# A change to a kernel

A Trainium2 kernel in raw Bass. Each change is traced through the code before it is run; then its result is given, and at the end why.

## The inputs

From the reference program:

~~~python
D_MODEL = 2048
BATCH = 1
SEQ = 512
DEPTH = 1
CHUNK = 64
EPS = 1e-6
SSM_WIDTH = D_MODEL // 4
SSM_GROUP = 16
SSM_GROUPS = SSM_WIDTH // SSM_GROUP
SSM_STATE = 64
MLSTM_WIDTH = D_MODEL - SSM_WIDTH
MLSTM_HEADS = 4
MLSTM_HEAD_DIM = MLSTM_WIDTH // MLSTM_HEADS
CONV_WIDTH = 4
PEER_HEADS = 8
PEER_QUERY_DIM = 256
PEER_NKEYS = 128
PEER_TOPK = 16
PEER_EXPERTS = PEER_NKEYS * PEER_NKEYS
PEER_TOKEN_BLOCK = 128
IN_SPLITS = (SSM_WIDTH, MLSTM_WIDTH, MLSTM_WIDTH, MLSTM_HEADS, MLSTM_HEADS, D_MODEL, D_MODEL)
IN_WIDTH = sum(IN_SPLITS)
IN_OFFSETS = tuple(int(o) for o in np.cumsum(IN_SPLITS)[:-1])
kernel_name = 'hybrid_s5_mlstm_peer_block'
~~~

The reference program's inputs, by name, type and shape:

~~~text
x: float32 [1, 512, 2048]
norm1_g: float32 [1, 2048]
w_in: float32 [1, 2048, 7688]
lam_re: float32 [1, 32, 64]
lam_im: float32 [1, 32, 64]
log_dt: float32 [1, 32]
b_re: float32 [1, 32, 64, 16]
b_im: float32 [1, 32, 64, 16]
c_re: float32 [1, 32, 16, 64]
c_im: float32 [1, 32, 16, 64]
d_skip: float32 [1, 512]
w_glu: float32 [1, 512, 4096]
conv_w: float32 [1, 4, 1536]
conv_b: float32 [1, 1536]
w_q: float32 [1, 4, 384, 384]
w_k: float32 [1, 4, 384, 384]
w_v: float32 [1, 4, 384, 384]
b_i: float32 [1, 4]
b_f: float32 [1, 4]
mh_gain: float32 [1, 1536]
mlstm_skip: float32 [1, 1536]
w_mlstm_out: float32 [1, 1536, 2048]
w_out: float32 [1, 2048, 2048]
norm2_g: float32 [1, 2048]
w_query: float32 [1, 2048, 2048]
key1: float32 [1, 8, 128, 128]
key2: float32 [1, 8, 128, 128]
expert_u: float32 [1, 16384, 2048]
expert_v: float32 [1, 16384, 2048]
norm_f_g: float32 [2048]
~~~

## The kernel

This version passes the check below. Parts that the changes do not touch are left out, as marked.

~~~python
from contextlib import ExitStack
import numpy as np
import concourse.bass as bass
from concourse import mybir
ALU = mybir.AluOpType
ACT = mybir.ActivationFunctionType
AX_X = mybir.AxisListType.X
F32 = mybir.dt.float32
F32R = mybir.dt.float32r
I32 = mybir.dt.int32
U32 = mybir.dt.uint32
P = 128
T = 512
D = 2048
KC = D // P
SSM_W, ML_W, HEADS, HD = 512, 1536, 4, 384
SC, MC, HC = SSM_W // P, ML_W // P, HD // P
TB = T // P
STATE, GROUP, GROUPS = 64, 16, 32
PH, NKEY, TOPK = 8, 128, 16
EPS = 1e-6
UNIT = 2048
U_SSM, U_XM, U_Z, U_GA, U_GB = 0, 4, 16, 28, 44
U_GLU, U_QKV, U_YB, U_WO = 60, 68, 76, 92
U_HEAD = 108
U_FILL = U_HEAD + 6 * PH
U_GATE = U_FILL + 4
U_LAST = U_GATE + 32
U_DOWN = U_LAST + 4
GROUPS_E = 32
N_FILL, N_GATE, N_LAST = 4 * PH, 4 * PH + 4, 4 * PH + 36
EARLY = (N_LAST + 4) // 4
U_PAIR = U_DOWN + 4 * (EARLY - 1)
N_STREAM = U_PAIR + 8 * (GROUPS_E - EARLY) + 4
O_GLU, O_QKV, O_YB, O_WO, O_UP = 60, 92, 132, 148, 164
V_G1, V_G2, V_GF, V_DSKIP, V_CW, V_CB, V_GAIN, V_SKIP = 0, 16, 32, 48, 52, 100, 112, 124
V_LRE, V_LIM, V_LDT, V_BI, V_BF, N_VEC = 136, 152, 168, 184, 185, 186
LOG2E, LN2_HI, LN2_LO = 1.4426950408889634, 0.693359375, -2.12194440e-4
ROUND = 12582912.0
HALF_PI = (1.5703125, 4.837512969970703125e-4, 7.54978995489188216e-8)
NEG_BIG = -3.0e38
S5_STEPS, ML_STEPS, PK_STEPS, PICK_STEPS = 164, 27, 67, 64
def build(nc, a, out_d):
    ctx = ExitStack()
    with ctx:
        base = (nc.sbuf_base + 63) // 64 * 64
        room = nc.sbuf_usable_end - base
        def S(name, shape, dt, kb):
            size = 4 * int(np.prod(shape[1:]))
            assert kb * 1024 + size <= room, (name, kb * 1024 + size, room)
            return nc.alloc_sbuf_tensor_at(name, shape, dt, offset=base + int(kb * 1024))
        def sem(name):
            return ctx.enter_context(nc.semaphore(name))
# ... lines 54 to 101 left out
        k_lo = S("k_lo", [P, HC, T], F32R, 114)
        v_hi = S("v_hi", [P, TB, HD], F32R, 120)
        v_lo = S("v_lo", [P, TB, HD], F32R, 126)
        p_hi = S("p_hi", [P, TB, T], F32R, 132)
        p_lo = S("p_lo", [P, TB, T], F32R, 140)
# ... lines 107 to 115 left out
        ex = S("ex", [P, 2, T], F32, 188)
        hh = S("hh", [P, HC, T], F32, 192)
        rd = S("rd", [P, T], F32, 198)
        gcol = S("gcol", [P, TB], F32, 200)
        mg_hi = S("mg_hi", [P, KC, T], F32R, 96)
# ... lines 121 to 133 left out
        tw = S("tw", [P, 256], F32, 196)
        v12 = S("v12", [P, 2, TB, TOPK], F32, 197)
        i12u = S("i12u", [P, 2, TB, TOPK], U32, 197.5)
        i12 = S("i12", [P, 2, TB, TOPK], F32, 198)
        cand = S("cand", [P, TB, TOPK, TOPK], F32, 88)
        eq = S("eq", [P, TB * TOPK, TOPK], F32, 92)
        tv = S("tv", [P, TB, TOPK], F32, 198.5)
        pos = S("pos", [P, TB, TOPK], U32, 198.75)
        ab_u = S("ab_u", [P, 2, TB, TOPK], U32, 199)
        ab = S("ab", [P, 2, TB, TOPK], F32, 199.5)
        ge = S("ge", [P, TB, TOPK], F32, 200)
        gz = S("gz", [P, 2, TB], F32, 200.25)
        slot = S("slot", [P, 3, TB, PH, TOPK], F32, 176)
        sgl = S("sgl", [P, 2, T], F32, 192)
        slot_t = S("slot_t", [P, 2, T], F32, 82)
        gate_hi = S("gate_hi", [P, T], F32R, 80)
        gate_lo = S("gate_lo", [P, T], F32, 86)
        hot_i = S("hot_i", [P, 2, 8, P], F32R, 48)
        hot_j = S("hot_j", [P, 2, 8, P], F32, 56)
        hot_jh = S("hot_jh", [P, 2, 8, P], F32R, 64)
        hot_jl = S("hot_jl", [P, 2, 8, P], F32R, 72)
        gst = S("gst", [P, 2, P, 32], F32, 160)
        gl = S("gl", [P, 2, T], F32, 196)
        gg = S("gg", [P, 2, 16, P], F32, 80)
        act_hi = S("act_hi", [P, 2, 4, T], F32R, 160)
        act_lo = S("act_lo", [P, 2, 4, T], F32R, 176)
        fin = S("fin", [P, 2, T], F32, 96)
        def bank(name):
            return ctx.enter_context(nc.psum_tensor(name, [P, T], F32))
        mm = [bank("mm0"), bank("mm1")]
        sb_ = [bank("sc0"), bank("sc1")]
        dn, st = bank("dn"), bank("st")
        pv = [bank("pv0"), bank("pv1")]
        vo = [pv[0], pv[1], sb_[0], sb_[1]]
        hsq = (ex[:, 0, :], ex[:, 1, :], pf[:, 0, :])
        eqs = (eq[:], cand[:].rearrange("p b k a -> p (b k) a"))
        spill = nc.dram_tensor("spill", (56, P, T), F32).ap()
        ya_d = nc.dram_tensor("ya_d", (KC, P, T), F32).ap()
        gates_d = nc.dram_tensor("gates_d", (3, HEADS, T), F32).ap()
        h2_d = nc.dram_tensor("h2_d", (P, KC, T), F32).ap()
        up_d = nc.dram_tensor("up_d", (4 * EARLY, P, T), F32).ap()
        g_d = nc.dram_tensor("g_d", (16, P, P, 32), F32).ap()
        raw_in = [sem("raw_in0"), sem("raw_in1")]
        hi_done, lo_done = sem("hi_done"), sem("lo_done")
        proj_done, proj_free = sem("proj_done"), sem("proj_free")
        vec_in, x_in = sem("vec_in"), [sem(f"x_in{i}") for i in range(4)]
        wif_in, craw_in = sem("wif_in"), sem("craw_in")
        const_done, onesr_done = sem("const_done"), sem("onesr_done")
        sq_done, ssq_done, rt_done, rs_done = sem("sq_done"), sem("ssq_done"), sem("rt_done"), sem("rs_done")
        xn_done, ahi_done, alo_done = sem("xn_done"), sem("ahi_done"), sem("alo_done")
        stage_out = [sem("stage_out0"), sem("stage_out1")]
        if_done, ge_sem, gates_done, gates_out = sem("if_done"), sem("ge_sem"), sem("gates_done"), sem("gates_out")
        coef_done, chunk_done, bc_in = sem("coef_done"), sem("chunk_done"), sem("bc_in")
        bu_done, bus_done, tab_done, rot_done = sem("bu_done"), sem("bus_done"), sem("tab_done"), sem("rot_done")
        prot_done, scan_done, out_r_done, out_i_done = sem("prot_done"), sem("scan_done"), sem("out_r_done"), sem("out_i_done")
        cm_done, yp_done, yg_done, yhi_done, ylo_done = sem("cm_done"), sem("yp_done"), sem("yg_done"), sem("yhi_done"), sem("ylo_done")
        sg_done, ya_done = sem("sg_done"), sem("ya_done")
        sa_in, ya_out = [sem("sa_in0"), sem("sa_in1")], [sem("ya_out0"), sem("ya_out1")]
        xm_in, sz_in, bcst_in = sem("xm_in"), sem("sz_in"), sem("bcst_in")
        cv_done, silu_done, xchi_done, xclo_done = sem("cv_done"), sem("silu_done"), sem("xchi_done"), sem("xclo_done")
        xmhi_done, xmlo_done = sem("xmhi_done"), sem("xmlo_done")
        qkv_hi_done = sem("qkv_hi_done")
        s_done, en_done, ex_done = sem("s_done"), sem("en_done"), sem("ex_done")
        pf_done, phi_done, plo_done = sem("pf_done"), sem("phi_done"), sem("plo_done")
        den_done, pv_done, pv_free, hz_done = sem("den_done"), sem("pv_done"), sem("pv_free"), sem("hz_done")
        mu_done, hc_done, hsq_done, var_done = sem("mu_done"), sem("hc_done"), sem("hsq_done"), sem("var_done")
        std_done, xs_done, hf_done, hfhi_done, hflo_done = sem("std_done"), sem("xs_done"), sem("hf_done"), sem("hfhi_done"), sem("hflo_done")
        yl_in = [sem("yl_in0"), sem("yl_in1")]
# ... lines 202 to 223 left out
        def _(sp):
            for i in range(4):
                sp.dma_start(x[:, 4 * i:4 * i + 4, :], a["xT"][:, 4 * i:4 * i + 4, :]).then_inc(x_in[i], 16)
            for k in range(2):
                sp.dma_start(raw[:, k, :], a["stream"][k]).then_inc(raw_in[k], 16)
            with sp.Fori(1, N_STREAM // 2) as m:
                for k in range(2):
                    sp.wait_ge(hi_done, 2 * m + k - 1)
                    sp.wait_ge(lo_done, 2 * m + k - 1)
                    sp.dma_start(raw[:, k, :], a["stream"][2 * m + k]).then_inc(raw_in[k], 16)
        @block.gpsimd
        def _(pool):
            n = [0]
            def step(ins):
                n[0] += 1
                ins.then_inc(pool_step, 1)
                pool.wait_ge(pool_step, n[0])
# ... lines 241 to 293 left out
            def conv_lo(h, c):
                pool.wait_ge(xchi_done, 3 * h + c + 1)
                pool.tensor_tensor(xc_lo[:, 3 * h + c, :], xcf[:, c % 2, :],
                                   xc_hi[:, 3 * h + c, :].bitcast(F32), ALU.subtract).then_inc(xclo_done, 1)
            for c in range(HC):
                conv_lo(0, c)
            def glu_block(p, b):
                pool.wait_ge(proj_free, O_GLU + 4 * p + 2 * b + 2)
                pool.wait_ge(sa_in[b], 16 * p + 16)
                pool.tensor_tensor(vt[:, b, :], vt[:, b, :], sa[:, b, :], ALU.mult).then_inc(ya_done, 1)
                pool.wait_ge(ya_done, 2 * p + b + 1)
                pool.dma_start(ya_d[2 * p + b], vt[:, b, :]).then_inc(ya_out[b], 16)
# ... lines 306 to 313 left out
            def z_gate(h):
                pool.wait_ge(sz_in, 16 * h + 16)
                for c in range(HC):
                    pool.wait_ge(pv_free, 3 * h + c + 1)
                    pool.tensor_tensor(hh[:, c, :], hh[:, c, :], sz[:, c, :], ALU.mult).then_inc(hz_done, 1)
            def skips(h):
                for c in range(HC):
                    if c >= 2:
                        pool.wait_ge(hf_done, 3 * h + c - 1)
                    pool.tensor_tensor(xcf[:, c % 2, :], xc_hi[:, 3 * h + c, :].bitcast(F32),
                                       xc_lo[:, 3 * h + c, :].bitcast(F32), ALU.add).then_inc(xs_done, 1)
            def key_unit_lo(h):
                m = U_QKV // 2 + h
                pool.wait_ge(lo_done, 2 * m + 1)
                pool.wait_ge(hi_done, 2 * m + 2)
                pool.tensor_tensor(wlo[:, 1, :], raw[:, 1, :], whi[:, 1, :].bitcast(F32), ALU.subtract)\
                    .then_inc(lo_done, 1)
            def xm_low(h):
                for c in range(HC):
                    pool.wait_ge(xmhi_done, 3 * h + c + 1)
                    pool.tensor_tensor(xm_lo[:, c, :], xmr[:, c, :], xm_hi[:, c, :].bitcast(F32), ALU.subtract)\
                        .then_inc(xmlo_done, 1)
            def head(h, first, last):
# ... lines 337 to 342 left out
                pool.wait_ge(en_done, 4 * h)
                pool.wait_ge(pv_free, 3 * h)
                pool.dma_start(m_bc[:], gates_d[1, h].partition_broadcast(P)).then_inc(bcst_in, 16)
                pool.dma_start(em_bc[:], gates_d[2, h].partition_broadcast(P)).then_inc(bcst_in, 16)
# ... lines 347 to 353 left out
                if not first:
                    pool.wait_ge(xclo_done, 3 * h + (3 if last else 6))
                    skips(h - 1)
                if not last:
# ... lines 358 to 387 left out
            def next_lo(m, k):
                nm, nk = (m, 1) if k == 0 else (m + 1, 0)
                pool.wait_ge(hi_done, 2 * nm + nk + 1)
                pool.tensor_tensor(wlo[:, nk, :], raw[:, nk, :], whi[:, nk, :].bitcast(F32), ALU.subtract)\
                    .then_inc(lo_done, 1)
            def indices(hd):
                for r in range(2):
                    pool.wait_ge(eq_done, 2 * hd + r + 1)
                    for tb in range(TB):
                        e = eqs[r][:, tb * TOPK:(tb + 1) * TOPK, :]
                        last = pool.tensor_tensor(
                            e, e, i12[:, r, tb, :].unsqueeze(1).to_broadcast([P, TOPK, TOPK]), ALU.mult)
                    last.then_inc(eqm_done, 1)
            def head_lo(hd, units):
                for n in units:
                    next_lo(U_HEAD // 2 + 3 * hd + n // 2, n % 2)
# ... lines 404 to 414 left out
            def hot_low(n, b):
                pool.wait_ge(hotj_done, n + 1)
                pool.tensor_tensor(hot_jl[:, b, :, :], hot_j[:, b, :, :],
                                   lo_cols[:, n, :].unsqueeze(2).to_broadcast([P, 8, P]), ALU.mult)\
                    .then_inc(hotl_done, 1)
# ... lines 420 to 459 left out
        def _(act):
            def met():
                act.wait_ge(const_done, 4)
            def split_hi(m, k, free=None):
                act.wait_ge(raw_in[k], 16 * m + 16)
                if free is not None:
                    act.wait_ge(*free)
                act.activation(whi[:, k, :], raw[:, k, :], ACT.Copy).then_inc(hi_done, 1)
            def next_hi(m, k, free):
                nm, nk = (m, 1) if k == 0 else (m + 1, 0)
                split_hi(nm, nk, free)
            def squares(r, src):
                for d in range(KC):
                    if 16 * r + d >= 2:
                        act.wait_ge(ssq_done, 16 * r + d - 1)
                    if r == 0 and d % 4 == 0:
                        act.wait_ge(x_in[d // 4], 16)
                    act.activation(sq[:, d % 2, :], src[:, d, :], ACT.Square).then_inc(sq_done, 1)
                act.wait_ge(ms_done, r + 1)
                act.activation(rs[:], ms[:], ACT.Sqrt).then_inc(rt_done, 1)
# ... lines 480 to 491 left out
            def spilled(m, k, func):
                next_hi(m, k, (proj_done, 2 * m + k))
                act.wait_ge(proj_done, 2 * m + k + 1)
                act.wait_ge(stage_out[k], 16 * (m - U_XM // 2))
                act.activation(stage[:, k, :], mm[k][:], func).then_inc(proj_free, 1)
                act.wait_ge(proj_free, 2 * m + k + 1)
                act.dma_start(spill[2 * m + k - U_XM], stage[:, k, :]).then_inc(stage_out[k], 16)
# ... lines 499 to 526 left out
            def conv_high(h, c):
                act.wait_ge(cv_done, 3 * h + c + 1)
                if c == 2:
                    act.wait_ge(xclo_done, 3 * h + 1)
                act.activation(xcf[:, c % 2, :], cv[:, c % 2, :], ACT.Silu).then_inc(silu_done, 1)
                met()
                act.wait_ge(silu_done, 3 * h + c + 1)
                act.activation(xc_hi[:, 3 * h + c, :], xcf[:, c % 2, :], ACT.Copy).then_inc(xchi_done, 1)
# ... lines 535 to 540 left out
            with act.Fori(0, 4) as q:
                for k in range(2):
                    next_hi(U_GLU // 2 + q, k, (proj_done, O_GLU + 8 * q + 4 * k))
                    for b in range(2):
                        act.wait_ge(proj_done, O_GLU + 8 * q + 4 * k + 2 * b + 2)
                        act.wait_ge(proj_free, O_GLU + 8 * q + 4 * k + 2 * b - 2)
                        act.activation(sgt[:, b, :], (mm, pv)[b][1][:], ACT.Sigmoid).then_inc(sg_done, 1)
            def xm_high(h):
                act.wait_ge(xm_in, 16 * h + 16)
                for c in range(HC):
                    act.activation(xm_hi[:, c, :], xmr[:, c, :], ACT.Copy).then_inc(xmhi_done, 1)
            def tail_squares(h):
                for c in range(HC):
                    act.wait_ge(hc_done, 3 * h + c + 1)
                    act.activation(hsq[c], hh[:, c, :], ACT.Square).then_inc(hsq_done, 1)
            def tail_root(h):
                act.wait_ge(msd_done, h + 1)
                act.activation(rs[:], cv[:, 0, :], ACT.Sqrt).then_inc(std_done, 1)
            def tail_high(h):
                for c in range(HC):
                    met()
                    act.wait_ge(hf_done, 3 * h + c + 1)
                    act.activation(xc_hi[:, 3 * h + c, :], hh[:, c, :], ACT.Copy).then_inc(hfhi_done, 1)
            def head(h, first, last):
                def qkv(j):
                    act.wait_ge(proj_done, O_QKV + 10 * h + j + 1)
                    src, scale = mm[j % 2][:], HD ** -0.5 if 3 <= j < 6 else 1.0
                    dst = q_hi[:, j, :] if j < 3 else k_hi[:, j - 3, :] if j < 6 else v_hi[:, j - 6, :]
                    act.activation(dst, src if j < 6 else src[:, 0:HD], ACT.Copy, scale=scale).then_inc(qkv_hi_done, 1)
                def weights(s):
                    act.wait_ge(en_done, 4 * h + s + 1)
                    act.activation(ex[:, s % 2, 0:T - P * s], ex[:, s % 2, 0:T - P * s], ACT.Exp).then_inc(ex_done, 1)
                def weighted_high(s):
                    act.wait_ge(pf_done, 4 * h + s + 1)
                    act.activation(p_hi[:, s, P * s:T], pf[:, s % 2, 0:T - P * s], ACT.Copy).then_inc(phi_done, 1)
# ... lines 576 to 638 left out
            def stored_up(half, k):
                n = 2 * half + k
                act.wait_ge(proj_done, O_UP + n + 1)
                act.wait_ge(up_out[k], 16 * half)
                act.activation(sgl[:, k, :], mm[k][:], ACT.Gelu_apprx_tanh).then_inc(proj_free, 1)
                act.wait_ge(proj_free, O_UP + n + 1)
                act.dma_start(up_d[n], sgl[:, k, :]).then_inc(up_out[k], 16)
            def queries(hd):
                m = U_HEAD // 2 + 3 * hd
                for k in range(2):
                    next_hi(m, k, (proj_done, O_UP + 4 * hd) if k == 0 else (qp_done, 2 * hd + 1))
                    act.wait_ge(qp_done, 2 * hd + k + 1)
                    act.wait_ge(sco_done, 2 * hd)
                    act.activation(qq_hi[:, k, :], pv[k][:], ACT.Copy).then_inc(qhi_done, 1)
            def ups(hd):
                m = U_HEAD // 2 + 3 * hd
                for jj in range(4):
                    next_hi(m + 1 + jj // 2, jj % 2,
                            (qp_done, 2 * hd + 2) if jj == 0 else (proj_done, O_UP + 4 * hd + jj))
                    stored_up(2 * hd + jj // 2, jj % 2)
            def softmax_exp(hd):
                act.wait_ge(gsub_done, hd + 1)
                act.activation(ge[:], ge[:], ACT.Exp).then_inc(gexp_done, 1)
# ... lines 662 to 694 left out
            def act_high(g, par, jj):
                act.activation(act_hi[:, par, jj, :], gl[:, jj % 2, :], ACT.Copy).then_inc(acthi_done, 1)
# ... lines 697 to 732 left out
        def _(dve):
            n = [0]
            def step(ins):
                n[0] += 1
                ins.then_inc(dve_step, 1)
                dve.wait_ge(dve_step, n[0])
            def stepper(s, at):
                k = [0]
                def one(ins, wait=True, apart=False):
                    k[0] += 1
                    ins.then_inc(s, 1)
                    if wait:
                        dve.wait_ge(s, at + k[0])
                    if apart:
                        carrier()
                return one, k
            def carrier():
                dve.sem_inc(waited, 1)
            def split_lo(m, k):
                dve.wait_ge(hi_done, 2 * m + k + 1)
                dve.tensor_tensor(wlo[:, k, :], raw[:, k, :], whi[:, k, :].bitcast(F32), ALU.subtract)\
                    .then_inc(lo_done, 1)
            def next_lo(m, k):
                nm, nk = (m, 1) if k == 0 else (m + 1, 0)
                split_lo(nm, nk)
            def newton(one, y, ms_, tmp):
                one(dve.tensor_tensor(tmp, y, y, ALU.mult))
                one(dve.tensor_tensor(tmp, tmp, ms_, ALU.mult))
                one(dve.tensor_scalar(tmp, tmp, -0.5, 1.5, ALU.mult, ALU.add))
                one(dve.tensor_tensor(y, y, tmp, ALU.mult))
            def norm_scale(r):
                dve.wait_ge(ssq_done, KC * (r + 1))
                dve.tensor_scalar(ms[:], st[:], 1.0 / D, EPS, ALU.mult, ALU.add).then_inc(ms_done, 1)
                dve.wait_ge(rt_done, r + 1)
                step(dve.reciprocal(rs[:], rs[:]))
                dve.wait_ge(ms_done, r + 1)
                newton(step, rs[:], ms[:], nt[:])
            def cols(v0, nv):
                return vec[:, v0:v0 + nv].rearrange("p (d o) -> p d o", o=1)
            dve.wait_ge(vec_in, 16)
            norm_scale(0)
            def xn(d):
                dve.scalar_tensor_tensor(x[:, d, :], x[:, d, :], cols(V_G1, KC)[:, d, :], rs[:],
                                         ALU.mult, ALU.mult).then_inc(xn_done, 1)
            def xlo(d):
                dve.wait_ge(ahi_done, d + 1)
                dve.tensor_tensor(hn_lo[:, d, :], x[:, d, :], hn_hi[:, d, :].bitcast(F32), ALU.subtract)\
                    .then_inc(alo_done, 1)
# ... lines 781 to 788 left out
            C = {}
            def col(name):
                if name not in C:
                    C[name] = len(C)
                return cw[:, C[name], :]
            def ts(o, i, s1, s2, o1, o2=None):
                step(dve.tensor_scalar(o, i, s1, s2, o1, o2) if o2 is not None else
                     dve.tensor_scalar(o, i, s1, None, o1))
            def tt(o, i, j, op):
                step(dve.tensor_tensor(o, i, j, op))
            def stt(o, i, s, j, o1, o2):
                step(dve.scalar_tensor_tensor(o, i, s, j, o1, o2))
            radius = col("radius")
            def exp_of(o, i):
                xx, nn, rr, qq = col("xx"), col("nn"), col("rr"), col("qq")
                ts(xx, i, -88.02, 89.0, ALU.max, ALU.min)
                ts(nn, xx, LOG2E, ROUND, ALU.mult, ALU.add)
                ts(nn, nn, -ROUND, None, ALU.add)
                stt(rr, nn, -LN2_HI, xx, ALU.mult, ALU.add)
                stt(rr, nn, -LN2_LO, rr, ALU.mult, ALU.add)
                ts(qq, rr, 1.0 / 5040, None, ALU.mult)
                for c in (1.0 / 720, 1.0 / 120, 1.0 / 24, 1.0 / 6, 0.5, 1.0):
                    stt(qq, qq, c, rr, ALU.add, ALU.mult)
                ts(xx.bitcast(I32), nn, 127.0, 8388608.0, ALU.add, ALU.mult)
                stt(o, qq, 1.0, xx, ALU.add, ALU.mult)
# ... lines 814 to 891 left out
            go, gm, g5 = (gout[0:HEADS, i, :] for i in range(3))
            ts(gi, pv[0][0:HEADS, :], vec[0:HEADS, V_BI:V_BI + 1], None, ALU.add)
            ts(gf, pv[0][32:32 + HEADS, :], vec[32:32 + HEADS, V_BF:V_BF + 1], None, ALU.add)
            dve.scalar_tensor_tensor(g1, gf, -1.0, gf, ALU.mult, ALU.max).then_inc(ge_sem, 1)
            with dve.Fori(U_Z // 2, U_GA // 2 - 1) as m:
# ... lines 897 to 917 left out
            with dve.Fori(0, SC) as c:
                one, count = stepper(s5_step, S5_STEPS * c)
                dve.wait_ge(chunk_done, c + 1)
                for k in range(4):
                    m = U_GA // 2 + 4 * c + k
                    next_lo(m, 0)
                    dve.wait_ge(out_i_done, 4 * c + k - 1 if k else 4 * c)
                    tc_, ts_ = tab[:, k % 2, 0, :], tab[:, k % 2, 1, :]
                    one(dve.memset(tc_[:, 0:1], 1.0), wait=False)
                    one(dve.memset(ts_[:, 0:1], 0.0))
                    for lv in range(9):
# ... lines 929 to 936 left out
                        if lv < 8:
                            one(ins)
                        else:
                            ins.then_inc(tab_done, 1)
                    dve.wait_ge(tab_done, 4 * c + k + 1)
# ... lines 942 to 964 left out
            def conv(one, h, c):
                dve.wait_ge(silu_done, 3 * h + 1 if c == 2 else 3 * h)
                o, i = cv[:, c % 2, :], xmr[:, c, :]
                tap = [cols(V_CW + MC * j, MC)[:, 3 * h + c, :] for j in range(4)]
                one(dve.tensor_scalar(o, i, tap[3], cols(V_CB, MC)[:, 3 * h + c, :], ALU.mult, ALU.add))
                for lag in (1, 2, 3):
                    ins = dve.scalar_tensor_tensor(o[:, lag:T], i[:, 0:T - lag], tap[3 - lag], o[:, lag:T],
                                                   ALU.mult, ALU.add)
                    if lag < 3:
                        one(ins)
                    else:
                        ins.then_inc(cv_done, 1)
            dve.wait_ge(xm_in, 16)
            for c in range(HC):
                conv(step, 0, c)
            with dve.Fori(0, 4) as q:
                for k in range(2):
                    next_lo(U_GLU // 2 + q, k)
                    for b in range(2):
                        f = 4 * q + 2 * k + b
                        dve.wait_ge(sg_done, f + 1)
                        dve.wait_ge(ya_out[b], 16 * (2 * q + k))
                        dve.tensor_tensor(vt[:, b, :], (mm, pv)[b][0][:], sgt[:, b, :], ALU.mult).then_inc(proj_free, 2)
            def centre(h):
                dve.wait_ge(mu_done, h + 1)
                for c in range(HC):
                    dve.scalar_tensor_tensor(hh[:, c, :], st[:], -1.0 / HD, hh[:, c, :], ALU.mult, ALU.add)\
                        .then_inc(hc_done, 1)
            def variance(h, conv_after):
                dve.wait_ge(var_done, h + 1)
                if conv_after:
                    dve.wait_ge(silu_done, 3 * h + 8)
                dve.tensor_scalar(cv[:, 0, :], dn[:], 1.0 / HD, EPS, ALU.mult, ALU.add).then_inc(msd_done, 1)
            def scale(one, h):
                dve.wait_ge(std_done, h + 1)
                one(dve.reciprocal(rs[:], rs[:]))
                newton(one, rs[:], cv[:, 0, :], cv[:, 1, :])
            def finish(one, h):
                for c in range(HC):
                    one(dve.tensor_tensor(hh[:, c, :], hh[:, c, :], rs[:], ALU.mult), wait=False)
                    dve.wait_ge(xs_done, 3 * h + c + 1)
                    one(dve.tensor_scalar(xcf[:, c % 2, :], xcf[:, c % 2, :], cols(V_SKIP, MC)[:, 3 * h + c, :], None,
                                          ALU.mult))
                    dve.scalar_tensor_tensor(hh[:, c, :], hh[:, c, :], cols(V_GAIN, MC)[:, 3 * h + c, :],
                                             xcf[:, c % 2, :], ALU.mult, ALU.add).then_inc(hf_done, 1)
                for c in range(HC):
                    dve.wait_ge(hfhi_done, 3 * h + c + 1)
                    dve.tensor_tensor(xc_lo[:, 3 * h + c, :], hh[:, c, :], xc_hi[:, 3 * h + c, :].bitcast(F32),
                                      ALU.subtract).then_inc(hflo_done, 1)
            def head(one, h, first, last):
                def qkv(j):
                    dve.wait_ge(qkv_hi_done, 10 * h + j + 1)
                    src = mm[j % 2]
                    if j < 3:
                        ins = dve.tensor_tensor(q_lo[:, j, :], src[:], q_hi[:, j, :].bitcast(F32), ALU.subtract)
                    elif j < 6:
                        ins = dve.scalar_tensor_tensor(k_lo[:, j - 3, :], src[:], HD ** -0.5,
                                                       k_hi[:, j - 3, :].bitcast(F32), ALU.mult, ALU.subtract)
                    else:
                        ins = dve.tensor_tensor(v_lo[:, j - 6, :], src[:, 0:HD], v_hi[:, j - 6, :].bitcast(F32),
                                                ALU.subtract)
                    ins.then_inc(proj_free, 1)
                def exponent(s):
                    dve.tensor_scalar(ex[:, s % 2, 0:T - P * s], m_bc[:, P * s:T], gcol[:, s:s + 1], 0.0,
                                      ALU.add, ALU.min).then_inc(en_done, 1)
                def weighted(s):
                    w = T - P * s
                    dve.wait_ge(ex_done, 4 * h + s + 1)
                    one(dve.tensor_tensor(ex[:, s % 2, 0:P], ex[:, s % 2, 0:P], tri[:], ALU.mult))
                    dve.wait_ge(s_done, 4 * h + s + 1)
                    dve.tensor_tensor(pf[:, s % 2, 0:w], sb_[s % 2][:, 0:w], ex[:, s % 2, 0:w], ALU.mult)\
                        .then_inc(pf_done, 1)
                def weighted_low(s):
                    dve.wait_ge(phi_done, 4 * h + s + 1)
                    dve.tensor_tensor(p_lo[:, s, P * s:T], pf[:, s % 2, 0:T - P * s],
                                      p_hi[:, s, P * s:T].bitcast(F32), ALU.subtract).then_inc(plo_done, 1)
# ... lines 1041 to 1053 left out
                    variance(h - 1, not last)
                dve.wait_ge(bcst_in, 48 * h + 48)
                exponent(0)
                exponent(1)
                weighted(0)
                weighted(1)
                qkv(6)
                weighted_low(0)
                exponent(2)
                qkv(7)
                weighted_low(1)
                exponent(3)
                weighted(2)
                qkv(8)
                weighted_low(2)
                weighted(3)
                qkv(9)
                weighted_low(3)
                dve.wait_ge(lo_done, U_QKV + 2 * h + 2)
                split_lo(U_QKV // 2 + h + 1, 0)
                if not first:
                    scale(one, h - 1)
                if not last:
                    conv(one, h + 1, 2)
                dve.wait_ge(den_done, h + 1)
                one(dve.scalar_tensor_tensor(rd[:], dn[:], -1.0, em_bc[:], ALU.mult, ALU.max))
                one(dve.tensor_tensor(rd[:], dn[:], rd[:], ALU.max))
                one(dve.reciprocal(rd[:], rd[:]))
                if not first:
                    finish(one, h - 1)
                dve.wait_ge(hflo_done, 3 * h)
                for c in range(HC):
                    dve.wait_ge(pv_done, 3 * h + c + 1)
                    dve.tensor_tensor(hh[:, c, :], pv[c % 2][:], rd[:], ALU.mult).then_inc(pv_free, 1)
            for b in range(2):
                dve.wait_ge(ya_out[b], 16 * 8)
            one, count = stepper(ml_step, 0)
            head(one, 0, True, False)
            steps0 = count[0]
            with dve.Fori(1, HEADS - 1) as h:
                one, count = stepper(ml_step, steps0 + ML_STEPS * (h - 1))
                head(one, h, False, False)
                assert count[0] == ML_STEPS, count
            one, count = stepper(ml_step, steps0 + ML_STEPS * (HEADS - 2))
            head(one, HEADS - 1, False, True)
            centre(HEADS - 1)
            variance(HEADS - 1, False)
            scale(one, HEADS - 1)
            finish(one, HEADS - 1)
            with dve.Fori(0, KC // 2) as p:
                for k in range(2):
                    next_lo(U_YB // 2 + p, k)
                    dve.wait_ge(yl_in[k], 32 * p + 32)
                    dve.wait_ge(proj_done, O_YB + 2 * p + k + 1)
                    dve.tensor_tensor(mt[:, k, :], mm[k][:], sbl[:, k, :], ALU.mult).then_inc(proj_free, 1)
                    dve.wait_ge(proj_free, O_YB + 2 * p + k + 1)
                    dve.tensor_tensor(mt[:, k, :], mt[:, k, :], yal[:, k, :], ALU.add).then_inc(mt_done, 1)
                    dve.wait_ge(mghi_done, 2 * p + k + 1)
                    dve.tensor_tensor(mg_lo[:, 2 * p + k, :], mt[:, k, :], mg_hi[:, 2 * p + k, :].bitcast(F32),
                                      ALU.subtract).then_inc(mglo_done, 1)
            with dve.Fori(0, KC // 2) as p:
                for k in range(2):
                    next_lo(U_WO // 2 + p, k)
                    dve.wait_ge(xr_in[k], 16 * p + 16)
                    dve.wait_ge(proj_done, O_WO + 2 * p + k + 1)
                    dve.tensor_tensor(h2[:, 2 * p + k, :], mm[k][:], xres[:, k, :], ALU.add).then_inc(proj_free, 1)
            norm_scale(1)
            def tn(d, k):
                dve.wait_ge(alo_done, KC + d - 1)
                dve.scalar_tensor_tensor(xt[:, k, :], h2[:, d, :], cols(V_G2, KC)[:, d, :], rs[:],
                                         ALU.mult, ALU.mult).then_inc(xn_done, 1)
            def tlo(d, k):
                dve.wait_ge(ahi_done, KC + d + 1)
                dve.tensor_tensor(t_lo[:, d, :], xt[:, k, :], t_hi[:, d, :].bitcast(F32), ALU.subtract)\
                    .then_inc(alo_done, 1)
# ... lines 1129 to 1138 left out
            def top16(one, vals, vo_, io_):
                width = vals.shape[-1]
                one(dve.max(vo_[:, 0:8], vals), apart=True)
                one(dve.max_index(io_[:, 0:8], vo_[:, 0:8], vals), wait=False)
                one(dve.match_replace(tw[:, 0:width], vo_[:, 0:8], vals, NEG_BIG), apart=True)
                one(dve.max(vo_[:, 8:16], tw[:, 0:width]), apart=True)
                one(dve.max_index(io_[:, 8:16], vo_[:, 8:16], tw[:, 0:width]), apart=True)
            def query_lo(hd):
                for k in range(2):
                    dve.wait_ge(qhi_done, 2 * hd + k + 1)
                    dve.tensor_tensor(qq_lo[:, k, :], pv[k][:], qq_hi[:, k, :].bitcast(F32), ALU.subtract)\
                        .then_inc(qlo_done, 1)
            def picks(one, hd):
# ... lines 1152 to 1172 left out
            def gates(one, hd):
                dve.wait_ge(gexp_done, hd + 1)
                one(dve.tensor_reduce(gz[:, 0, :], ge[:], AX_X, ALU.add))
                one(dve.reciprocal(gz[:, 1, :], gz[:, 0, :]))
                one(dve.tensor_tensor(slot[:, 0, :, hd, :], ge[:], gz[:, 1, :].unsqueeze(2)
                                      .to_broadcast([P, TB, TOPK]), ALU.mult), wait=False)
                for r in range(2):
                    dve.wait_ge(eqm_done, 2 * hd + r + 1)
                    dve.tensor_reduce(slot[:, 1 + r, :, hd, :], eqs[r].rearrange("p (b k) a -> p b k a", b=TB),
                                      AX_X, ALU.add).then_inc(slot_done, 1)
# ... lines 1183 to 1212 left out
            def gate(par, jj, num):
                g3 = gl[:, jj % 2, :].rearrange("p (n t) -> p n t", n=16)
                dve.tensor_tensor(g3, g3, gg[:, par, :, :].rearrange("p n (j t) -> p n j t", j=4)[:, :, jj, :],
                                  ALU.mult).then_inc(gated_done, 1)
            def act_low(par, jj, num):
                dve.wait_ge(acthi_done, num + 1)
                dve.tensor_tensor(act_lo[:, par, jj, :], gl[:, jj % 2, :], act_hi[:, par, jj, :].bitcast(F32),
                                  ALU.subtract).then_inc(actlo_done, 1)
            def add_down(g, jj):
                for b in range(4):
                    dve.wait_ge(v_done, 16 * g + 4 * jj + b + 1)
                    dve.tensor_tensor(h2[:, 4 * jj + b, :], h2[:, 4 * jj + b, :], vo[b][:], ALU.add)\
                        .then_inc(v_free, 1)
# ... lines 1226 to 1269 left out
        def _(pe):
            def mm3(out, lh, ll, rh, rl, start, stop):
                pe.matmul(out, lh, rh, start=start, stop=False)
                pe.matmul(out, lh, rl, start=False, stop=False)
                return pe.matmul(out, ll, rh, start=False, stop=stop)
            def w(k, c0, width=P):
                return whi[:, k, c0:c0 + width], wlo[:, k, c0:c0 + width]
            def proj(m, k, o, rh, rl, kc=KC, b=None, c0=0, wait=True):
                if wait:
                    pe.wait_ge(lo_done, 2 * m + k + 1)
                pe.wait_ge(proj_free, o - 1)
                out = mm[k if b is None else b][:]
                for d in range(kc):
                    last = mm3(out, *w(k, c0 + P * d), rh[:, d, :], rl[:, d, :], d == 0, d == kc - 1)
                last.then_inc(proj_done, 1)
            def sum_squares(r):
                for d in range(KC):
                    pe.wait_ge(sq_done, KC * r + d + 1)
                    pe.matmul(st[:], ones[:], sq[:, d % 2, :], start=(d == 0), stop=(d == KC - 1))\
                        .then_inc(ssq_done, 1)
            pe.wait_ge(const_done, 4)
            sum_squares(0)
            pe.wait_ge(lo_done, 1)
            for d in range(KC):
                pe.wait_ge(alo_done, d + 1)
                last = mm3(mm[0][:], *w(0, P * d), hn_hi[:, d, :], hn_lo[:, d, :], d == 0, d == KC - 1)
            last.then_inc(proj_done, 1)
            pe.wait_ge(lo_done, 2)
            for d in range(KC):
                last = mm3(mm[1][:], *w(1, P * d), hn_hi[:, d, :], hn_lo[:, d, :], d == 0, d == KC - 1)
            last.then_inc(proj_done, 1)
            for nu in (2, 3):
                proj(nu // 2, nu % 2, nu, hn_hi, hn_lo)
            pe.wait_ge(wif_in, 16)
            for d in range(KC):
                last = pe.matmul(pv[0][0:64, :], wif[:, d, :], x[:, d, :], start=(d == 0), stop=(d == KC - 1))
            last.then_inc(if_done, 1)
            with pe.Fori(U_XM // 2, U_GA // 2) as m:
                for k in range(2):
                    proj(m, k, 2 * m + k, hn_hi, hn_lo)
            def s5_out(c, k):
                pe.wait_ge(out_r_done, 4 * c + k + 1)
                pe.matmul(dn[32 * k:32 * k + 32, :], cc[:, 0, k, :], rout[:, 0, :], start=True, stop=False)
                pe.wait_ge(out_i_done, 4 * c + k + 1)
                pe.matmul(dn[32 * k:32 * k + 32, :], cc[:, 1, k, :], rout[:, 1, :], start=False, stop=True)\
                    .then_inc(cm_done, 1)
            with pe.Fori(0, SC) as c:
                for k in range(4):
                    m = U_GA // 2 + 4 * c + k
                    proj(m, 0, 2 * m, hn_hi, hn_lo)
                    if k:
                        s5_out(c, k - 1)
                    else:
                        pe.wait_ge(chunk_done, c + 1)
                        pe.wait_ge(bc_in, 16 * c + 16)
                        pe.wait_ge(ylo_done, c)
                    rows = slice(32 * k, 32 * k + 32)
                    pe.wait_ge(bus_done, 8 * c + 2 * k)
                    for r in range(2):
                        pe.matmul(sb_[r][:], bc[rows, r, :], uc[rows, :], start=True, stop=True).then_inc(bu_done, 1)
                    proj(m, 1, 2 * m + 1, hn_hi, hn_lo)
                s5_out(c, 3)
            pe.wait_ge(ylo_done, SC)
            pe.wait_ge(proj_free, O_GLU)
            with pe.Fori(0, 4) as q:
                for k in range(2):
                    pe.wait_ge(lo_done, U_GLU + 2 * q + k + 1)
                    for j in range(4):
                        pe.wait_ge(proj_free, O_GLU + 8 * q + 4 * k + 2 * (j // 2) - 2)
                        for d in range(SC):
                            last = mm3((mm, pv)[j // 2][j % 2][:], *w(k, 512 * j + P * d), y_hi[:, d, :], y_lo[:, d, :],
                                       d == 0, d == SC - 1)
                        last.then_inc(proj_done, 1)
            def mean(h):
                pe.wait_ge(hc_done, 3 * h)
                for c in range(HC):
                    pe.wait_ge(hz_done, 3 * h + c + 1)
                    last = pe.matmul(st[:], ones[:], hh[:, c, :], start=(c == 0), stop=(c == HC - 1))
                last.then_inc(mu_done, 1)
            def squares(h):
                for c in range(HC):
                    pe.wait_ge(hsq_done, 3 * h + c + 1)
                    last = pe.matmul(dn[:], ones[:], hsq[c], start=(c == 0), stop=(c == HC - 1))
                last.then_inc(var_done, 1)
            def head(h, first):
                ma = U_QKV // 2 + h
                o = O_QKV + 10 * h
                def qk(j):
                    pe.wait_ge(proj_free, o + j - 1)
                    for d in range(HC):
                        last = mm3(mm[j % 2][:], *w(j // 3, HD * d + P * (j % 3)), xc_hi[:, 3 * h + d, :],
                                   xc_lo[:, 3 * h + d, :], d == 0, d == HC - 1)
                    last.then_inc(proj_done, 1)
                def value(s):
                    pe.wait_ge(proj_free, o + 6 + s - 1)
                    for d in range(HC):
                        vh, vl = w(0, 3 * HD, HD) if d == 0 else w(1, (2 + d) * HD, HD)
                        ts_ = slice(P * s, P * s + P)
                        last = mm3(mm[s % 2][:, 0:HD], xm_hi[:, d, ts_], xm_lo[:, d, ts_], vh, vl, d == 0, d == HC - 1)
                    last.then_inc(proj_done, 1)
                def scores(s):
                    pe.wait_ge(pf_done, 4 * h + s - 1 if s >= 2 else 4 * h)
                    ks = slice(P * s, P * s + P)
                    for d in range(HC):
                        last = mm3(sb_[s % 2][:, 0:T - P * s], k_hi[:, d, ks], k_lo[:, d, ks],
                                   q_hi[:, d, P * s:T], q_lo[:, d, P * s:T], d == 0, d == HC - 1)
                    last.then_inc(s_done, 1)
                def den(s):
                    pe.wait_ge(plo_done, 4 * h + s + 1)
                    pe.matmul(dn[:, P * s:T], ones_r[:], p_hi[:, s, P * s:T], start=(s == 0), stop=False)
                    return pe.matmul(dn[:, P * s:T], ones_r[:], p_lo[:, s, P * s:T], start=False, stop=(s == TB - 1))
                pe.wait_ge(lo_done, 2 * ma + 1)
                pe.wait_ge(xclo_done, 3 * h + 3)
                for j in range(3):
                    qk(j)
                if not first:
                    mean(h - 1)
                pe.wait_ge(lo_done, 2 * ma + 2)
                for j in range(3, 6):
                    qk(j)
                if not first:
                    squares(h - 1)
                pe.wait_ge(proj_free, o + 6)
                scores(0)
                scores(1)
                pe.wait_ge(xmlo_done, 3 * h + 3)
                value(0)
                value(1)
                scores(2)
                value(2)
                scores(3)
                value(3)
                pe.wait_ge(msd_done, h)
                for s in range(TB):
                    last = den(s)
                last.then_inc(den_done, 1)
                pe.wait_ge(proj_free, o + 10)
                for c in range(HC):
                    pe.wait_ge(pv_free, 3 * h + 1 if c == 2 else 3 * h)
                    cs = slice(P * c, P * c + P)
                    for s in range(TB):
                        last = mm3(pv[c % 2][:, P * s:T], v_hi[:, s, cs], v_lo[:, s, cs],
                                   p_hi[:, s, P * s:T], p_lo[:, s, P * s:T], s == 0, s == TB - 1)
                    last.then_inc(pv_done, 1)
            pe.wait_ge(onesr_done, 1)
            head(0, True)
            with pe.Fori(1, HEADS) as h:
                head(h, False)
            mean(HEADS - 1)
            squares(HEADS - 1)
            pe.wait_ge(hflo_done, MC)
            with pe.Fori(0, KC // 2) as p:
                for k in range(2):
                    proj(U_YB // 2 + p, k, O_YB + 2 * p + k, xc_hi, xc_lo, MC)
            pe.wait_ge(mglo_done, KC)
            with pe.Fori(0, KC // 2) as p:
                for k in range(2):
                    proj(U_WO // 2 + p, k, O_WO + 2 * p + k, mg_hi, mg_lo)
            sum_squares(1)
            pe.wait_ge(alo_done, 2 * KC)
            pe.wait_ge(klo_done, 1)
            with pe.Fori(0, PH) as hd:
                m = U_HEAD // 2 + 3 * hd
                for k in range(2):
                    pe.wait_ge(lo_done, 2 * m + k + 1)
                    pe.wait_ge(qlo_done, 2 * hd)
                    for d in range(KC):
                        last = mm3(pv[k][:], *w(k, P * d), t_hi[:, d, :], t_lo[:, d, :], d == 0, d == KC - 1)
                    last.then_inc(qp_done, 1)
                proj(m + 1, 0, O_UP + 4 * hd, t_hi, t_lo)
                for k in range(2):
                    pe.wait_ge(qlo_done, 2 * hd + k + 1)
                    pe.wait_ge(sco_free, 2 * hd)
                    for tb in range(TB):
                        ts_ = slice(P * tb, P * tb + P)
                        last = mm3(sb_[k][:, ts_], qq_hi[:, k, ts_], qq_lo[:, k, ts_],
                                   key_hi[:, hd, k, :], key_lo[:, hd, k, :], True, True)
                    last.then_inc(sco_done, 1)
                for jj in (1, 2, 3):
                    proj(m + 1 + jj // 2, jj % 2, O_UP + 4 * hd + jj, t_hi, t_lo)
            for jj in range(4):
                if jj == 3:
                    pe.wait_ge(slot_done, 2 * PH)
                    pe.wait_ge(qlo_done, 2 * PH)
                    for v in range(3):
                        for tb in range(TB):
                            last = pe.transpose((dn, pv[0], pv[1])[v][:, P * tb:P * tb + P],
                                                slot[:, v, tb, :, :].rearrange("p h k -> p (h k)"), ident[:])
                        last.then_inc(tr_done, 1)
                proj((U_FILL + jj) // 2, jj % 2, O_UP + N_FILL + jj, t_hi, t_lo)
            pe.sem_inc(hot_used, 4)
            with pe.Fori(0, 16) as r:
                for s in range(2):
# ... lines 1463 to 1465 left out
                    for q in range(2):
                        for d in range(8 * q, 8 * q + 8):
                            last = mm3(mm[s][:], *w(s, P * d), t_hi[:, d, :], t_lo[:, d, :], d == 0, d == KC - 1)
                        if q == 1:
                            last.then_inc(proj_done, 1)
# ... lines 1471 to 1483 left out
            def down(k, g, par, m, v0):
                pe.wait_ge(lo_done, 2 * m + k + 1)
                pe.wait_ge(actlo_done, 4 * g + 4)
                for b in range(4):
                    pe.wait_ge(v_free, v0 + b + 1)
                    for jj in range(4):
                        last = mm3(vo[b][:], *w(k, 512 * jj + P * b), act_hi[:, par, jj, :],
                                   act_lo[:, par, jj, :], jj == 0, jj == 3)
                    last.then_inc(v_done, 1)
# ... lines 1493 to 1506 left out
def _blocks(w):
    din, f = w.shape
    return w.reshape(din // P, P, f // P, P).transpose(2, 1, 0, 3).reshape(f // P, P, din)
# ... lines 1510 to 1538 left out
    def put(at, x):
        x = x.reshape(-1, P).T
        v[:, at:at + x.shape[1]] = x
# ... lines 1542 to 1555 left out
def _s5_tables(i):
    b_tab = np.zeros((SC + 1, P, 2, P), np.float32)
    c_tab = np.zeros((P, 2, 16, 32), np.float32)
    for g in range(GROUPS):
        c, k, half = g // 8, g // 2 % 4, g % 2
        ch, st = 32 * k + GROUP * half, STATE * half
        for r, (b, cm) in enumerate((("b_re", "c_re"), ("b_im", "c_im"))):
            b_tab[c, ch:ch + GROUP, r, st:st + STATE] = i[b][0, g].T
            c_tab[st:st + STATE, r, g // 2, GROUP * half:GROUP * half + GROUP] = i[cm][0, g].T
    return b_tab, c_tab
def kernel(**inputs):
# ... lines 1567 to 1582 left out
    args = {n: nc.dram_tensor(n, v.shape, F32, kind="ExternalInput").ap() for n, v in arrays.items()}
    out = nc.dram_tensor("out", (P, KC, T), F32, kind="ExternalOutput").ap()
# ... lines 1585 to 1589 left out
~~~

## The check

Each version is built for the chip and then run in the instruction-level simulator with its race detector on. The run must end, and the outputs must be finite and agree with the reference within bounds. A version can fail by a data race, a semaphore race, a deadlock, NaN or inf, wrong values, a read of memory that it has not written, or a refusal by the build. The simulator fills memory that was never written with NaN and refuses most reads of bytes that still belong to an earlier tile. The race detector takes semaphore waits and drains, with what follows from them, as order. Queue order serves between TensorE's matmuls and transposes, except in the row-tile case below; on another engine it does not order a compute instruction's write after an earlier compute instruction's read, whatever the distance. It also counts as data races, when nothing orders them, two engines on one PSUM bank and 32-partition quadrant, reads included; two matmuls from different row tiles of one tiling mode into one bank and quadrant; and two Pool instructions in which different Q7 cores both read or both write the same 16 partitions, the cores being counted from each operand's start partition. A wait on an engine's compute instruction covers its earlier compute instructions. Most reads of SBUF or PSUM bytes last written under another tensor's name are refused, padding included.

## Change 1, to the kernel above

~~~diff
--- before.py
+++ after.py
@@ -164,6 +164,7 @@
         sb_ = [bank("sc0"), bank("sc1")]
         dn, st = bank("dn"), bank("st")
         pv = [bank("pv0"), bank("pv1")]
+        heads_out = [pv[0], pv[1], st]
         vo = [pv[0], pv[1], sb_[0], sb_[1]]
         hsq = (ex[:, 0, :], ex[:, 1, :], pf[:, 0, :])
         eqs = (eq[:], cand[:].rearrange("p b k a -> p (b k) a"))
@@ -1084,7 +1085,7 @@
                 dve.wait_ge(hflo_done, 3 * h)
                 for c in range(HC):
                     dve.wait_ge(pv_done, 3 * h + c + 1)
-                    dve.tensor_tensor(hh[:, c, :], pv[c % 2][:], rd[:], ALU.mult).then_inc(pv_free, 1)
+                    dve.tensor_tensor(hh[:, c, :], heads_out[c][:], rd[:], ALU.mult).then_inc(pv_free, 1)
             for b in range(2):
                 dve.wait_ge(ya_out[b], 16 * 8)
             one, count = stepper(ml_step, 0)
@@ -1341,7 +1342,7 @@
                                        d == 0, d == SC - 1)
                         last.then_inc(proj_done, 1)
             def mean(h):
-                pe.wait_ge(hc_done, 3 * h)
+                pe.wait_ge(pv_free, 3 * h + 3)
                 for c in range(HC):
                     pe.wait_ge(hz_done, 3 * h + c + 1)
                     last = pe.matmul(st[:], ones[:], hh[:, c, :], start=(c == 0), stop=(c == HC - 1))
@@ -1404,11 +1405,12 @@
                     last = den(s)
                 last.then_inc(den_done, 1)
                 pe.wait_ge(proj_free, o + 10)
+                pe.wait_ge(pv_free, 3 * h)
+                pe.wait_ge(hc_done, 3 * h)
                 for c in range(HC):
-                    pe.wait_ge(pv_free, 3 * h + 1 if c == 2 else 3 * h)
                     cs = slice(P * c, P * c + P)
                     for s in range(TB):
-                        last = mm3(pv[c % 2][:, P * s:T], v_hi[:, s, cs], v_lo[:, s, cs],
+                        last = mm3(heads_out[c][:, P * s:T], v_hi[:, s, cs], v_lo[:, s, cs],
                                    p_hi[:, s, P * s:T], p_lo[:, s, P * s:T], s == 0, s == TB - 1)
                     last.then_inc(pv_done, 1)
             pe.wait_ge(onesr_done, 1)
~~~

### Trace

1. Hunks in order.
   - New list `heads_out = [pv[0], pv[1], st]`: three existing PSUM banks, no allocation.
   - DVE `head`, last loop: source `pv[c % 2]` becomes `heads_out[c]`, so c=2 moves from pv0 to st.
   - PE `mean(h)`: wait `hc_done >= 3h` becomes `pv_free >= 3h + 3`.
   - PE `head`, output loop: per-c wait on `pv_free` (3h, 3h, 3h+1) removed; `pv_free >= 3h` and `hc_done >= 3h` added before the loop; the c=2 destination becomes st.

2. Operands. `HC = 384 // 128 = 3`, so c = 0, 1, 2 are Python ints that fit the list. st comes from `bank("st")`, shape [P, T] F32, like pv. The DVE instruction has one PSUM input, st, and SBUF rd, all starting at partition 0. The matmul slice `[:, P*s:T]` stays within one 2 KiB bank. Nothing is illegal here.

3. Accumulation in st. For s=0 the first matmul has `start=True` over columns 0..511; s=1..3 write 128.., 256.., 384.. with start False. The Trainium skill's PSUM page says that a first matmul clears bits over its own bank and quadrants, so st's old mean sums are overwritten and later s add. No other group is open in st: `mean` closes on c=2 before `scores`. The group is sound.

4. Is st free when PE writes c=2? Head 0: `hc_done >= 0` is trivial. The earlier printed reader of st is `norm_scale(0)` on DVE, `dve.tensor_scalar(ms[:], st[:], ...)`. PE waits `proj_free >= o + 10 = 102`, whose later increments come from DVE, in `qkv(9)`; a wait on an engine's compute instruction covers its earlier compute instructions. Ordered.
   Head 1: `mean(0)` writes st, then `centre(0)` reads it three times, hc_done = 3. PE waits `hc_done >= 3` before the outputs. Head 3: needs 9, from centres 0, 1 and 2. Each closes.

5. Is `mean` safe against the DVE read of st? In head 1, `mean(0)` waits `pv_free >= 3`, meaning all three reads of head 0, the st read included, have finished. In head 3, `mean(2)` waits 9; the final `mean(3)` waits 12 = 4 × 3. `hz_done >= 3h + c + 1` also follows `pv_free` through `z_gate`.

6. The removed wait in `mean(h)` kept the matmuls after `centre(h-1)`. Does something replace it? For `mean(3)`, PE itself waited `hc_done >= 9` inside head 3, earlier on its queue; for `mean(1)` in head 2, head 1 waited 3. The same semaphore value is met sooner, so the order remains.

7. The removed `pv_free >= 3h + 1` guarded pv0 reuse within one head. With c=2 in st, pv0 and pv1 are written once per head, and `pv_free >= 3h` covers the previous head's three reads. DVE reading pv0 while PE writes pv1 or st touches different banks, so no collision.

8. Did other code rely on PE stalling for that read? PE now may reach head h+1 before DVE runs its final loop. `qk(0)` waits `xclo_done >= 3(h+1) + 3` and `proj_free`; `v_hi` and `p_hi` are rewritten only after `proj_done` or later `pf_done`, which follow the output matmuls in PE order. dn is rewritten by `squares(h)` only after `hsq_done`, which follows `hc_done` and hence the rd computation on DVE. hh is rewritten only after `hflo_done`. No lost order shows.

9. Deadlock? Head h outputs need `hc_done >= 3h`. The lines holding the call of `centre(h - 1)` are partly left out, but `variance(h - 1, ...)` stands early in DVE's head and itself waits `var_done`, which needs `hsq_done` from `hc_done`. PE's earlier `msd_done >= h` before `den` already requires that chain, so the new `hc_done` wait is met by then. `pv_free >= 3h` was already demanded at c=0, and `mean(h-1)`'s wait is met by the previous DVE loop, which needs only pv_done (now freed sooner) and `hflo_done`. No cycle.

10. After the heads, `sum_squares(1)` writes st; PE has passed `hflo_done >= MC = 12`, which follows `finish(3)` and so `centre(3)`. Each semaphore keeps a single incrementing engine, so no competing increment arises.

11. Forecast. The riskiest access is the c=2 matmul into st beside `centre(h-1)`'s reads; `pe.wait_ge(hc_done, 3 * h)` closes it, and `pe.wait_ge(pv_free, 3 * h + 3)` closes the reverse. Remaining doubt lies in unprinted uses of st. A pass is expected.

Verdict before the run: it passes the check (chance of passing: 94 in 100).

### Result

The version passed the check.

## Why change 1 passed

A near version failed with a data race:

~~~text
PsumBankConflict: PSUM bank conflict (core 0): PE WRITE(st) and the earlier DVE READ(st) both use PSUM bank 5, partitions 0-31, and nothing orders them: the earlier instruction is DVE instruction #1247 and engine PE is only synchronized with DVE instructions through #1245.
Prior Instruction I-4436 : DVE TensorTensor wait:S[pv_done]>=12 out=[dt.float32@hh_112_set+1024:[[1536, 128], [1, 512]]] in=[dt.float32@st_set:[[512, 128], [1, 512]], dt.float32@rd_113_set:[[512, 128], [1, 512]]] op=AluOpType.mult  update:S[pv_free]++1
[cut]
~~~

From that version to this one:

~~~diff
--- before.py
+++ after.py
@@ -1343,5 +1343,5 @@
                         last.then_inc(proj_done, 1)
             def mean(h):
-                pe.wait_ge(hc_done, 3 * h)
+                pe.wait_ge(pv_free, 3 * h + 3)
                 for c in range(HC):
                     pe.wait_ge(hz_done, 3 * h + c + 1)
~~~

Putting the c=2 head output in st makes DVE read a bank that `mean` overwrites next. The tightest place is `mean(h)`: its first matmul into st, with start at c=0, comes right after `pe.wait_ge(hz_done, 3 * h + c + 1)`. `z_gate` lets that count rise after `pv_free >= 3 * h + c + 1`, so at c=0 it covers only the c=0 read, not the c=2 read of st two DVE instructions later. `pe.wait_ge(pv_free, 3 * h + 3)` requires all three reads of that head.

The near version had `pe.wait_ge(hc_done, 3 * h)` there instead. Its failing read waits `pv_done>=12`, which is head 3, c=2. PE was synchronized through #1245 while that read is #1247; this fits `mean(3)` waiting `hz_done >= 10`, hence `pv_free >= 10`, the c=0 read. Likely the PE write is that first matmul, since the message prints no PE instruction.

The opposite order, PE's c=2 output after `centre(h - 1)` reads st, is held by `pe.wait_ge(hc_done, 3 * h)` before the output loop. The deciding rule is in the check and the PSUM page: two engines on one bank and quadrant need an order.

On a chip. No chip run of this version is shown, and a pass in the simulator leaves that open.

The trace in hindsight. The forecast was right. Step 5 decided it: `pv_free >= 3h + 3` puts all three reads, the st read included, before `mean`; step 4 closed the reverse order.

Step 8, "hh is rewritten only after `hflo_done`": `z_gate` rewrites hh after `pv_free`, and `centre` after `mu_done`. Step 10, "Each semaphore keeps a single incrementing engine": `lo_done` is raised by DVE and Pool, and `proj_free` by ACT and DVE too; it holds for `pv_free`, `hc_done` and `pv_done`.

Step 9 rested partly on left-out lines around `centre(h - 1)`. The pass settles its deadlock doubt and, for the simulator, the unprinted uses of st.

To carry over. When an output moves into a PSUM bank that another matmul group reuses, check that the group's first write waits for the last read of that bank; a per-chunk wait such as `hz_done` at c=0 may cover only an earlier read.
